# A change to a kernel

A Trainium2 kernel in raw Bass. Each change is traced through the code before it is run; then its result is given, and at the end why.

## The inputs

From the reference program:

~~~python
D_MODEL = 1024
BATCH = 1
SEQ = 256
DEPTH = 2
N_META = 16
D_RNN = D_MODEL
LRU_HEADS = 16
LRU_HEAD_DIM = D_RNN // LRU_HEADS
CONV_A = 4
LRU_C = 8.0
D_CONV = D_MODEL
CONV_B = 3
N_GROUPS = 4
EXPERTS_PER_GROUP = 8
N_EXPERTS = N_GROUPS * EXPERTS_PER_GROUP
TOP_K = 2
D_EXPERT = D_MODEL // 2
BLK = 128
N_MIXERS = 2
N_A_LAYERS = (DEPTH + 1) // 2
N_B_LAYERS = DEPTH // 2
ALPHA = (2.0 * DEPTH) ** 0.25
BETA = (8.0 * DEPTH) ** -0.25
LN_EPS = 1e-5
SSM_GROUP = 16
N_GROUPS_2 = D_MODEL // SSM_GROUP
SSM_STATE = 64
DT_MIN = 1e-3
DT_MAX = 1e-1
N_HEADS = 8
QK_NOPE = 128
QK_ROPE = 64
V_HEAD = 128
Q_LORA = 384
KV_LORA = 256
ROPE_THETA = 10000.0
Q_BLOCK = 128
SM_SCALE = (QK_NOPE + QK_ROPE) ** -0.5
NEG_INF = -1e30
D_FF = 4 * D_MODEL
N_A_LAYERS_2 = DEPTH // 2
N_B_LAYERS_2 = DEPTH - N_A_LAYERS_2
DN_ALPHA = (2 * DEPTH) ** 0.25
DN_BETA = (8 * DEPTH) ** -0.25
RMS_EPS = 1e-6
_drawn_inputs = setup_inputs
def setup_inputs(seed=0):
    out = dict(first_inputs(seed))
    for name, value in second_inputs(seed + 1).items():
        if name != "x":
            out[name + "_2"] = value
    return out
def setup_inputs(seed=0):
    import zlib
    import numpy as np
    out = dict(_drawn_inputs(seed))
    spreads = {}
    factors = {'lru_conv_b': 3.752,
     'lru_b_a': 8.0,
     'lru_b_i': 8.0,
     'moe_b_group': 8.0,
     'moe_b_expert': 7.02,
     'ssm_lam_re_2': 64.0,
     'ssm_lam_im_2': 45.768,
     'ssm_log_dt_2': 46.848,
     'ssm_b_re_2': 63.936,
     'ssm_b_im_2': 64.0,
     'ssm_c_re_2': 64.0,
     'ssm_c_im_2': 64.0,
     'kv_norm_g_2': 8.0,
     'q_norm_g_2': 8.0}
    for name, (base, spread) in spreads.items():
        noise = np.random.default_rng([zlib.crc32(name.encode()), seed]).standard_normal(out[name].shape)
        drawn = base * np.exp(spread * noise) if base else spread * noise
        out[name] = __import__('jax').numpy.asarray(drawn.astype(out[name].dtype))
    for name, factor in factors.items():
        out[name] = (out[name] * factor).astype(out[name].dtype)
    return out
~~~

## The kernel

This version passes the check below. Parts that the changes do not touch are left out, as marked.

~~~python
from contextlib import ExitStack
import math
import numpy as np
import concourse.bass as bass
from concourse import mybir
F32 = mybir.dt.float32
I32 = mybir.dt.int32
U32 = mybir.dt.uint32
ALU = mybir.AluOpType
ACT = mybir.ActivationFunctionType
AX = mybir.AxisListType
P = 128
D = 1024
DC = D // P
NMETA = 16
SEQ = 256
T = NMETA + SEQ
BLOCKS = [(0, NMETA), (NMETA, P), (NMETA + P, P)]
# ... lines 19 to 22 left out
NE = NG * EPG
DE = D // 2
CAP = 32
# ... lines 26 to 39 left out
NCH = SEQ // CHUNK
# ... lines 41 to 47 left out
HEADS, NOPE, ROPE, VH = 8, 128, 64, 128
QL, KVL = 384, 256
SM_SCALE = (NOPE + ROPE) ** -0.5
DFF = 4 * D
NPAIR = DFF // P // 2
BIG = 1.0e30
# ... lines 54 to 59 left out
def first_and_second_block(nc, a, out):
    tab_dram = nc.dram_tensor("s5_tables", [3, P, SLOT], F32).ap()
    ctx = ExitStack()
    with ctx:
        def sb(name, shape, dt=F32):
# ... lines 65 to 70 left out
        def share(kind, counts):
            total = 0
            for name, n in counts:
                shared[name], base[name] = kind, total
                total += n
        for kind in ("var", "sd", "normed"):
            share(kind, [(f"{n}_{kind}", len(b)) for n, b in ln_blocks.items()])
        for kind in ("turned", "hT"):
            share(kind, [(f"x_{kind}", 6)] + [(f"{n}_{kind}", 2 * len(b)) for n, b in ln_blocks.items()])
        share("mixed", [(f"{n}_mixed", len(b)) for n, b in ln_blocks.items() if n.startswith("mix")])
        share("piece", [(f"{n}_piece", 7 if n.startswith("mlp") else 1) for n in ln_blocks if not n.startswith("ffn")])
        share("products", [(f"{n}_products", 7) for n in ("s5", "mlp0", "mla", "mlp1")])
        share("sums", [(f"{n}_sums", k) for n, k in (("s5", 2), ("mlp0", 8), ("mla", 2), ("mlp1", 8))])
        for kind in ("gate_up", "silu", "hidT_ready", "down", "y_ready", "weights_in_slots", "combined"):
            share(kind, [(f"{kind}{l}", NE * (1 + (kind == "gate_up"))) for l in range(2)])
        share("one_hots", [(f"one_hots{l}", NGRP + 1) for l in range(2)])
        share("rows_picked", [(f"rows_picked{l}", NE) for l in range(2)])
        share("xT_ready", [(f"xT_ready{l}", NE + 1) for l in range(2)])
        for kind in ("logits", "choice", "ranks", "totals", "glog", "gexp", "vdiff", "vexp", "choices_ready",
                     "choices_turned", "choices_flat", "choices_spread", "spread_out", "rounds_known"):
            share(kind, [(f"{kind}{l}", 2 if kind in ("choice", "ranks") else 1) for l in range(2)])
        share("masked", [(f"masked{l}", 3 - l) for l in range(2)])
# ... lines 93 to 99 stand in the diff
        share("act_constants", [("lam_exp", 1), ("b_kept", 1), ("p_dt", 1), ("p_tanh", 1), ("p_sin", 4), ("rot_abs", 1), ("rot_ready", 3), ("s5_u_act", 2), ("glu_sig", 4), ("a_tab", 3),
                                ("latent_rms", 2), ("ckvT", 1), ("cqT_a", 2), ("cqT", 1)])
        share("pe_constants", [("par_turned", 1), ("mix0_left_mixed", 1), ("first_picked0", 1), ("gate_half0", 1), ("prep_turned", 23),
                               ("meta_combined", 1), ("mix1_left_mixed", 1), ("first_picked1", 1), ("gate_half1", 1), ("s5_spread", 2), ("s5_back", 2), ("ckv_turned", 1),
                               ("cq_turned", 1), ("qr_turned", 2), ("kr_turned", 1)])
        share("evacuated", [("lru_evac", 16), ("sc_copied", 12), ("s5_g", 2), ("glu_copied", GLU_UNITS)])
        share("left_ready", [("lru_z", 8), ("sc_z", 8), ("s5_y", 8), ("glu_done", 8), ("oT", 8)])
        share("meta_by_dve", [("meta_sum", 1), ("meta_square", 1), ("meta_normed", 1)])
        share("left_normed", [(f"{n}_left", 1) for n in ("mix0", "ffn0", "mix1", "ffn1", "mlp1")])
        share("taken", [("ffn0_taken", 2), ("ffn1_taken", 2)])
        share("gated", [("lru_conv", 8), ("sc_joined", 12), ("s5_rotated", DC), ("glu_joined", GLU_UNITS)])
        share("projected", [("lru_proj", 16), ("sc_unit", 12), ("glu_proj", 8)])
        share("projected_2", [("lru_gated", 8), ("s5_bu", DC), ("scores", 2 * HEADS)])
        share("projected_3", [("s5_summed", DC), ("weighed", HEADS)])
        sems = {}
        def S(name):
            name = shared.get(name, name)
            if name not in sems:
                sems[name] = nc.alloc_semaphore(name)
            return sems[name]
        def nth(name, count):
            return S(name), base.get(name, 0) + count
# ... lines 122 to 130 left out
        before = sb("before", [P, P])
# ... lines 132 to 151 left out
        ps = ctx.enter_context(nc.psum_tensor("ps", [P, 8, 512], F32))
# ... lines 153 to 183 left out
        for i, (n, c0) in enumerate((("lru_x0", D), ("lru_x1", D + 512), ("lru_y0", 0), ("lru_y1", 512))):
# ... lines 185 to 193 left out
        for hf in range(2):
            for i, (n, c0) in enumerate((("cg", D), ("v", 2 * D), ("bg", 0))):
# ... lines 196 to 219 left out
        place, turn, at = {}, {}, 0
# ... lines 221 to 224 left out
        def place_experts(l):
            six = [(at + j) % NSLOT for j in range(6)]
            sets = []
            for b in range(2):
# ... lines 229 to 231 left out
                sets.append({k: s[j] for j, k in enumerate(expert_order[l, b])})
# ... lines 233 to 243 left out
        for name, _, over in plan:
            if name.startswith("experts"):
                place_experts(int(name[-1]))
                at += NSLOT // 2
            else:
                s = at % NSLOT
# ... lines 250 to 252 left out
                at += 1
# ... lines 254 to 259 left out
        def region(start, *shape):
            n = 1
            for x in shape:
                n *= x
            v = work[:, start:start + n]
            if len(shape) == 2:
                return v.rearrange("p (a b) -> p a b", a=shape[0])
            if len(shape) == 3:
                return v.rearrange("p (a b c) -> p a b c", a=shape[0], b=shape[1])
            return v
        pair_bank = ((2, 6), (3, 7), (4, 0), (5, 1))
        def pair_part(j, first, n=1):
            bank, at = next((pair_bank[j % 4][i], row.index(first)) for i, row in enumerate(((2, 6, 1, 3), (4, 5, 7))) if first in row)
            return ps[:, bank, P * at:P * at + P * n]
# ... lines 274 to 276 left out
        def first_sums(p_):
            at = (2048, 5120)[p_] if p_ < 2 else 8192 + 4096 * (p_ % 2)
            return [region(at + 1024 * i, 4, 2, P) for i in range(3)]
# ... lines 280 to 296 left out
        def places_of(n, j):
# ... lines 298 to 307 left out
            return [work[:, at:at + 1024] for at in w], work[:, t:t + 1024]
# ... lines 309 to 331 left out
        TC = SEQ + CONV_B - 1
        HC = TC // 2
# ... lines 334 to 336 left out
        sc_a = region(0, 2, SEQ)
        sc_z = region(1300, DC, SEQ)
        sc_tok = [hT[:, :, NMETA - CONV_B + 1 + HC * b:NMETA - CONV_B + 1 + HC * b + HC] for b in range(2)]
        sc_s1, sc_s2, sc_s4 = (multi[:, 4 * HC * i:4 * HC * i + 4 * HC].rearrange("p (k n) -> p k n", k=4) for i in range(3))
        sc_s3 = sc_tok[1][:, 0:4]
# ... lines 342 to 347 left out
        def sc_sums(u):
            if u == 0:
                places = [work[:, 1812 + 512 * i:2324 + 512 * i] for i in range(3)]
            elif u % 2:
# ... lines 352 to 355 left out
        def sc_part(u, first, n=1):
# ... lines 357 to 359 left out
            at = HC * ((2, 6, 1) if first in (2, 6, 1) else (4, 5, 7)).index(first)
            return ps[:, bank, at:at + n * HC]
        def sc_factors(u, i):
            t1, t2, t4 = sc_sums(u)
            b11, t3, b21, b22 = sc_blocks(u)
            return {1: (b11, sc_tok[0][:, 0:4]), 2: (b21, sc_tok[0][:, 4:8]), 3: (b22, sc_s4), 4: (t4, sc_tok[1][:, 4:8]),
                    5: (t1, sc_s1), 6: (t2, sc_s2), 7: (t3, sc_s3)}[i]
# ... lines 367 to 411 left out
        s5_g = region(4096, DC, SEQ)
        s5_y = region(12288, DC, SEQ)
# ... lines 414 to 416 left out
        glu_val = [region(10752 + 512 * b, 2, SEQ) for b in range(2)]
        glu_gate = [region(11776, 2, SEQ), tmp_a[:, 512:1024].rearrange("p (e n) -> p e n", e=2)]
# ... lines 419 to 425 left out
        def glu_sums(u):
            at = (0, 1536, 6144, 7680)[u % 4]
            return [region(at + 512 * i, 4, P) for i in range(3)]
        def glu_factors(u, i):
            t1, t2, t4 = glu_sums(u)
            b11, t3, b21, b22 = glu_blocks(u)
            return {1: (b11, glu_tok[0][:, 0:4]), 2: (b21, glu_tok[0][:, 4:8]), 3: (b22, glu_s4), 4: (t4, glu_tok[1][:, 4:8]),
                    5: (t1, glu_s1), 6: (t2, glu_s2), 7: (t3, glu_s3)}[i]
        ff = region(0, DFF // P, SEQ)
        qnT = region(0, HEADS, SEQ)
        knT = region(2048, HEADS, SEQ)
        val = region(4096, 2, HEADS * VH)
        qrT = region(6144, HEADS // 2, SEQ)
        krT = region(7168, SEQ)
        def head_and_block(u):
            return 2 * (u // 4) + u % 2, u // 2 % 2
        def score_part(u, n):
            pair = u // 2
            at = SEQ * (pair // 2 % 2)
            return ps[:, (2 + 2 * (pair % 2) + u % 2) % 4, at:at + n]
        oT = region(8192, HEADS, SEQ)
        ckv = region(9472, 2, KVL + ROPE)
        cq = region(10112, 2, QL)
        ckvT = region(10880, KVL // P, SEQ)
        cqT = region(11392, QL // P, SEQ)
        cos_t = region(12160, 2, ROPE // 2)
        sin_t = region(12224, 2, ROPE // 2)
        ang = region(12288, 2, ROPE // 2)
        angk = region(12352, 2, ROPE // 2)
        qr_in = region(12416, HEADS, ROPE)
        qr_rot = region(12928, HEADS, ROPE)
        prob = [region(13568 + 256 * b, SEQ) for b in range(2)] + [region(12416 + 256 * b, SEQ) for b in range(2)]
        probT = [region(14080 + 256 * b, 2, P) for b in range(2)]
        sq_sum = region(14592, 64)
# ... lines 460 to 479 left out
        def _(sp):
# ... lines 481 to 483 left out
            def load_experts(l, name):
                w = {"gate": a["moe_w_gate"][l], "up": a["moe_w_up"][l], "down": a["moe_w_down"][l]}
                def load(e, kind):
# ... lines 487 to 493 left out
                    elif kind == "down":
# ... lines 495 to 527 left out
                for e in range(2, NE):
                    if e != EXTRA:
                        for kind in ("gate", "up", "down"):
                            if (e, kind) == (EARLY, "down"):
                                load(AHEAD, kind)
                            elif (e, kind) != (AHEAD, "down"):
# ... lines 534 to 561 left out
            for i, w in enumerate((a["lru_w_a"][0], a["lru_w_i"][0])):
# ... lines 563 to 581 left out
            for h, signal in enumerate((nth("mlp1_left", 1), nth("mlp1_normed", 2))):
                sp.wait_ge(*signal)
                c = slice(512 * h, 512 * h + 512)
                sp.dma_start(out[0, P:SEQ, c], hres[:, 2, c]).then_inc(S("stored"), 16)
            sp.wait_ge(*nth("stored", 48))
        @block.gpsimd
        def _(pool):
            step = [0]
            def link(ins):
                step[0] += 1
                ins.then_inc(S("pool_step"), 1)
                pool.wait_ge(*nth("pool_step", step[0]))
            link(nc.gpsimd.memset(ones[:, :], 1.0))
            nc.gpsimd.affine_select(out=before[:, :], in_=ones[:, :], compare_op=ALU.is_gt, fill=0.0,
# ... lines 596 to 625 left out
            def load_s5():
                for i, src in enumerate((a["ssm_lam_re_2"][0], a["ssm_lam_im_2"][0])):
                    pool.dma_start(pre[0:SG, i, :], src).then_inc(S("s5_loaded"), 16)
                pool.dma_start(pre[0:SG, 2, 0:1], a["ssm_log_dt_2"][0].rearrange("(g o) -> g o", o=1)).then_inc(S("s5_loaded"), 16)
                for i, src in enumerate((a["ssm_b_re_2"][0], a["ssm_b_im_2"][0])):
                    pool.dma_start(raw_b[:, i], src).then_inc(S("s5_loaded"), 16)
                for i, src in enumerate((a["ssm_c_re_2"][0], a["ssm_c_im_2"][0])):
                    pool.dma_start(s5_c[:, i], src.rearrange("(m q) c p -> (q c) m p", q=8)).then_inc(S("s5_loaded"), 16)
            broadcast_rows("mix0")
            pool.wait_ge(*nth("down0", EXTRA + 1))
            broadcast_rows("ffn0")
            load_s5()
            def sc_differences(u):
                b11, b12, b21, b22 = sc_blocks(u)
                t1, t2, t4 = sc_sums(u)
# ... lines 641 to 648 stand in the diff
                    link(nc.gpsimd.tensor_tensor(t1, b12, b11, ALU.subtract))
                    link(nc.gpsimd.tensor_tensor(t2, b22, t1, ALU.subtract))
                    nc.gpsimd.tensor_tensor(t4, b21, t2, ALU.subtract)
                else:
                    nc.gpsimd.tensor_tensor(t1, b12, b11, ALU.subtract).then_inc(S("sc_diff"), 1)
                nc.gpsimd.tensor_tensor(b12, b22, b12, ALU.subtract).then_inc(S("sc_diff"), 1)
            sc_differences(0)
            sc_differences(1)
            pool.wait_ge(*nth("maps_ready", 1))
            for t, (at_, n) in enumerate(((13124, 2048), (4884, SLOT), (8980, SLOT))):
# ... lines 659 to 698 left out
        def _(pe):
            def transposes(n, blocks, hold, only=None, bank=0, left=None, between=None):
                for i, b in enumerate(blocks):
# ... lines 702 to 706 left out
                    elif hold:
# ... lines 708 to 728 left out
            def project_part(name, c, bank, at, t0, n):
                w = slot_view(name, DC, 512)
                for k in range(DC):
                    mm = pe.matmul(ps[:, bank, at:at + n], w[:, k, P * c:P * c + P], hT[:, k, t0:t0 + n],
# ... lines 733 to 780 left out
            def rows_by_products(n, ready, first=4, order=((1, 0), (2, 0), (1, 1), (2, 1), (6, 0), (5, 0), (6, 1), (5, 1))):
                for i, j in order + ((3, 0), (3, 1), (7, 0), (7, 1), (4, 0), (4, 1)):
# ... lines 783 to 792 left out
                    elif i == 7:
# ... lines 794 to 806 left out
            def pair(g):
# ... lines 808 to 817 left out
            def dispatch(blocks, bank):
                for k in range(DC):
                    at = CAP * k
                    for i, b in enumerate(blocks):
                        m = BLOCKS[b][1]
                        mm = pe.matmul(ps[:, bank, at:at + CAP], hres[0:m, b, k:D:DC],
                                       one_hot[0:m, i, 0:CAP], start=(i == 0), stop=(i == len(blocks) - 1), skip_group_check=True)
                return mm
            def pick_rows(l, blocks, e):
                for i, b in enumerate(blocks):
# ... lines 828 to 833 left out
            def combine_rows(l, w, y, first):
                for b in (1, 2):
                    t0 = BLOCKS[b][0] - (0 if l == 0 else NMETA)
                    for q in range(4):
                        r = slice(32 * q, 32 * q + 32)
                        mm = pe.matmul(ps[:, q, SEQ * (b - 1):SEQ * b], w[r, t0:t0 + P], y[r, :],
# ... lines 840 to 846 left out
            def s5_turns(n):
# ... lines 848 to 854 left out
                elif n <= 4:
# ... lines 856 to 861 left out
                elif n <= 6:
# ... lines 863 to 866 left out
                elif n <= 8:
# ... lines 868 to 872 left out
                elif n == 9:
                    pe.wait_ge(*nth("s5_same", 1))
                    mm = pe.matmul(ps[:, 6, 0:ST], spread_ch, skip_in, start=True, stop=True)
                elif n <= 11:
# ... lines 877 to 881 left out
                elif n <= 14:
# ... lines 883 to 890 left out
            def keep_busy(n):
                for _ in range(n):
                    pe.matmul(ps[:, 5, 0:288], before[:, :], w_route[:, 1, :, :].rearrange("p k n -> p (k n)"), start=True, stop=True)
            def moe(l):
# ... lines 895 to 922 left out
                def running_ranks(out_, o, w):
                    for d_ in range(nb):
                        mm = pe.matmul(out_[:, w * d_:w * nb], (before if d_ == 0 else ones)[:, :], o[:, 0:w * (nb - d_)],
                                       start=(d_ == 0), stop=(d_ == nb - 1), skip_group_check=True)
# ... lines 927 to 931 left out
                for h in range(2):
                    for i, b in enumerate(blocks):
# ... lines 934 to 947 left out
                def turn_choices():
                    pe.wait_ge(*nth(f"choices_ready{l}", 1))
                    pe.wait_ge(*nth(f"rounds_known{l}", 1))
                    for i, b in enumerate(blocks):
                        m = BLOCKS[b][1]
                        at = BLOCKS[b][0] - (0 if l == 0 else NMETA)
                        mm = pe.transpose(ps[0:4, 7, at:at + m], choices[0:m, i, :], ident[0:m, 0:m])
                    mm.then_inc(S(f"choices_turned{l}"), 1)
                def spread_choices():
                    nt = T if l == 0 else SEQ
# ... lines 958 to 961 left out
                def keep_rows(b):
                    for q in range(4):
                        pe.matmul(ps[:, q, SEQ * (b - 1):SEQ * b], alphas, hres[:, b, 2 * P * q:2 * P * q + 2 * P],
                                  start=False, stop=False, skip_group_check=True)
                def weigh_in(e):
# ... lines 967 to 972 left out
                    elif l == 0:
# ... lines 974 to 977 left out
                for e in range(NE):
# ... lines 979 to 987 left out
                    else:
                        pe.wait_ge(loaded[gate_], (expert_turn[l, e, "gate"] + 1) * 16)
                        gu = pair(gate_)
# ... lines 991 to 999 left out
                    elif e not in (EARLY, NE - 1):
# ... lines 1001 to 1032 left out
                    elif e == EXTRA:
# ... lines 1034 to 1061 left out
                with pe.If(rounds > 1):
                    pe.wait_ge(*nth(f"y_ready{l}", NE))
                    with pe.Fori(1, rounds) as r:
                        with pe.Fori(0, NE) as e:
# ... lines 1066 to 1070 left out
                            gate_up(xT[0], 4, pair(0)).then_inc(S(f"more_gate_up{l}"), 1)
# ... lines 1072 to 1084 left out
            def lru_gates(m):
# ... lines 1086 to 1088 left out
                for i in range(2):
                    for j in range(2):
                        h = slice(64 * j, 64 * j + 64)
# ... lines 1092 to 1150 left out
            def sc_product(u, i):
                w, x = sc_factors(u, i)
                for k in range(4):
                    mm = pe.matmul(sc_part(u, i), w[:, k, :], x[:, k, :], start=(k == 0), stop=(k == 3), skip_group_check=True)
                return mm
            def sc_rest(u, products):
                for i in products:
                    if i == 3 and u >= 1:
                        pe.wait_ge(*nth("sc_copied", u))
                    mm = sc_product(u, i)
                mm.then_inc(S("sc_unit"), 1)
# ... lines 1162 to 1169 left out
            pe.wait_ge(*nth("ffn0_hT", 2))
            pe.wait_ge(*nth("meta_normed", 1))
            for u in range(3):
                slot_wait(pe, f"sc_{('cg', 'v', 'bg')[u]}0")
                if u == 1:
                    pe.wait_ge(*nth("ffn0_taken", 2))
                for i in (1, 2):
                    sc_product(u, i)
            transposes("ffn0", [1, 2], "ffn0_normed", bank=6, only=1)
            pe.wait_ge(*nth("ffn0_hT", 4))
# ... lines 1180 to 1188 stand in the diff
                if u % 6 < 3:
                    slot_wait(pe, f"sc_{('cg', 'v', 'bg')[u % 3]}{u // 6}")
                pe.wait_ge(*nth("sc_joined", u - 2))
                for i in (1, 2):
                    sc_product(u, i)
                sc_weights_wait(u)
                sc_rest(u, (6, 5, 7, 4, 3))
            pe.wait_ge(*nth("sc_joined", SC_UNITS - 2))
            rows_out("mix1", [1, 2], ["sc_out0", "sc_out1"], sc_z, NMETA, "sc_z")
            moe(1)
# ... lines 1199 to 1201 left out
            halves = (slice(0, 64), slice(64, 128))
            def s5_inputs(i):
                pe.wait_ge(*nth("ffn1_hT", 2 * i + 2))
                for k in range(CHUNK):
                    for q in range(4):
                        r = slice(32 * q, 32 * q + 32)
                        mm = pe.matmul(ps[:, 4 * i + q, 0:SEQ].rearrange("p (m c) -> p m c", m=DC), pick_ch[r, k, :],
# ... lines 1209 to 1229 left out
            def s5_far(g):
# ... lines 1231 to 1233 left out
                for t in range(4):
                    s = 4 * g + t
                    for term, (i, q) in enumerate(((0, q1[:, 0]), (1, q1[:, 1]), (0, q2[:, 1]), (1, q2[:, 0]))):
# ... lines 1237 to 1240 left out
            def s5_back(h):
# ... lines 1242 to 1246 left out
                for k in range(CHUNK):
                    for q in range(4):
                        mm = pe.matmul(ps[32 * q:32 * q + 32, bank + k // 2, SEQ * (k % 2):SEQ * (k % 2) + SEQ].rearrange("p (m c) -> p m c", m=4),
# ... lines 1250 to 1288 left out
            pe.wait_ge(*nth("glu_tokens", 1))
# ... lines 1290 to 1306 left out
            def ff_first(layer, before_):
# ... lines 1308 to 1318 left out
                pe.wait_ge(*nth(f"ff_tokens{layer}", 1))
# ... lines 1320 to 1378 left out
            wkv = slot_view("kv_b", 2, HEADS * (NOPE + VH)).rearrange("p k (h n) -> p k h n", h=HEADS)
            for h in range(HEADS):
                for k in range(2):
                    mm = pe.matmul(ps[:, 2 + h // 2, SEQ * (h % 2):SEQ * (h % 2) + SEQ], wkv[:, k, h, 0:NOPE], ckvT[:, k, :],
# ... lines 1383 to 1424 left out
            for h in range(HEADS):
                name = f"q_b{h // 4}"
                if h == HEADS - 2:
                    rope_turned()
                w = slot_view(name, 3, 768).rearrange("p k (h n) -> p k h n", h=4)
                if h % 2 == 0:
                    pe.wait_ge(*nth("keys_out", h // 2 + 1))
                for k in range(3):
                    mm = pe.matmul(ps[:, 2 + h // 2, SEQ * (h % 2):SEQ * (h % 2) + SEQ], w[:, k, h % 4, 0:NOPE], cqT[:, k, :],
                                   start=(k == 0), stop=(k == 2), skip_group_check=True)
                if h % 2:
                    mm.then_inc(S("queries"), 1)
            pe.wait_ge(*nth("attn_left", 1))
            def two_scores(u):
                h, b = head_and_block(u)
                if u >= 8:
                    pe.wait_ge(*nth("score_max", u - 6))
                n = P * (b + 1)
                for i in range(2):
                    pe.matmul(score_part(u + i, n), qnT[:, h + i, P * b:P * b + P], knT[:, h + i, 0:n], start=True, stop=False,
                              skip_group_check=True)
                for i in range(2):
                    r = slice(64 * i, 64 * i + 64)
                    pe.matmul(score_part(u + i, n), qrT[r, h // 2, P * b:P * b + P], krT[r, 0:n], start=False, stop=True,
                              skip_group_check=True).then_inc(S("scores"), 1)
            def turn(u):
                b = head_and_block(u)[1]
                pe.wait_ge(*nth("prob_normed", u + 1))
                if u >= 2:
                    pe.wait_ge(*nth("probT", u - 1))
                for c in range(b + 1):
                    mm = pe.transpose(ps[:, 4 + u % 2, P * c:P * c + P], prob[u % 4][:, P * c:P * c + P], ident[:, :])
                mm.then_inc(S("prob_turned"), 1)
            def weigh(u):
                h, b = head_and_block(u)
                pe.wait_ge(*nth("probT", u + 1))
                if h >= 2 and b == 0:
                    pe.wait_ge(*nth("oT", h - 1))
                for c in range(b + 1):
                    mm = pe.matmul(ps[:, 6 + h % 2, P * b:P * b + P], val[:, c, VH * h:VH * h + VH], probT[u % 2][:, c, :],
# ... lines 1465 to 1473 stand in the diff
                    weigh(u - 4)
            rows_by_products("mla", "oT")
            mlp(1, "mla")
        @block.scalar
        def _(act):
            A = nc.scalar.activation
            step = [0]
            def link(ins):
                step[0] += 1
                ins.then_inc(S("act_step"), 1)
                act.wait_ge(*nth("act_step", step[0]))
            def meta_sd():
                act.wait_ge(*nth("meta_squared", 1))
                A(meta_acc[:, 2, :], ps[:, 5, 0:NTAIL], ACT.Sqrt, scale=1.0 / D, bias=eps_t[:, 0:1]).then_inc(S("meta_sd"), 1)
            def evac_turned(n, blocks, bank=0, only=None, between=None):
                for i, b in enumerate(blocks):
# ... lines 1490 to 1503 left out
            def deviations(n, only=None):
                for i, b in enumerate(ln_blocks[n]):
# ... lines 1506 to 1509 left out
                    A(mean_var[0:m, i, 2:3], mean_var[0:m, i, 1:2], ACT.Sqrt, bias=eps_t[0:m, 0:1]).then_inc(S(f"{n}_sd"), 1)
            def s5_constants(e):
                if e == 8:
                    act.wait_ge(*nth("s5_loaded", 16 * 7))
                    A(raw_b[:, 2], raw_b[:, 0], ACT.Copy).then_inc(S("b_kept"), 1)
                    A(pre[0:SG, 2, 1:2], pre[0:SG, 2, 0:1], ACT.Exp).then_inc(S("p_dt"), 1)
# ... lines 1516 to 1518 left out
                    A(pre[0:SG, 8, :], pre[0:SG, 7, :], ACT.Sin, scale=0.5).then_inc(S("p_sin"), 1)
# ... lines 1520 to 1522 left out
                    A(pre[0:SG, 10, :], pre[0:SG, 10, :], ACT.Sin, scale=-1.0, bias=eps_t[0:SG, 1:2]).then_inc(S("p_sin"), 1)
                for n in TURNS_AT.get(e, ()):
# ... lines 1525 to 1528 left out
                    if 7 <= n <= 8:
                        act.wait_ge(*nth("prep_turned", n + 1))
                        A(c_states[n - 7], ps[:, 6, :].rearrange("p (s c) -> p s c", c=SC), ACT.Copy, scale=(1.0, -1.0)[n - 7])\
# ... lines 1532 to 1542 left out
            def rotations(e):
                if e == 12:
# ... lines 1545 to 1547 left out
                    A(s5_cos, s5_cos, ACT.Sin, scale=-2 * PI_IN, bias=eps_t[:, 1:2]).then_inc(S("rot_ready"), 1)
                if e == 13:
                    A(s5_sines[:, 0], s5_sines[:, 1], ACT.Sin, scale=2 * PI_IN).then_inc(S("rot_ready"), 1)
                    act.wait_ge(*nth("rot_ready", 2))
                    A(s5_sines[:, 1], s5_sines[:, 1], ACT.Sin, scale=-2 * PI_IN).then_inc(S("rot_ready"), 1)
            def s5_inputs_out(i):
                u_of = s5_u.rearrange("p (m q) c -> p q m c", q=4)
                act.wait_ge(*nth("s5_spread", i + 1))
                A(u_of[:, 0:2, :, 32 * i:32 * i + 32], ps[:, 4 * i:4 * i + 2, 0:SEQ].rearrange("p q (m c) -> p q m c", m=DC), ACT.Copy)\
                    .then_inc(S("s5_u_act"), 1)
            def moe(l):
                blocks = moe_blocks[l]
                nb = len(blocks)
                nt = T if l == 0 else SEQ
# ... lines 1562 to 1573 left out
                A(rt[:, 16:16 + 4 * nb], rt[:, 0:4 * nb], ACT.Exp).then_inc(S(f"gexp{l}"), 1)
                act.wait_ge(*nth(f"vdiff{l}", 1))
                A(rt[:, 36:36 + nb], rt[:, 32:32 + nb], ACT.Exp).then_inc(S(f"vexp{l}"), 1)
# ... lines 1577 to 1615 left out
            A(soft[:, 1, :], soft[:, 0, :], ACT.Exp, scale=-1.0).then_inc(S("lam_exp"), 1)
            def lru_gate_act(m):
                act.wait_ge(*nth("lru_gated", m + 1))
                A(lru_r[:, m, :], ps[:, m % 2, 0:T], ACT.Sigmoid, bias=par[:, m, 5:6]).then_inc(S("act_r"), 1)
                A(lru_i[:, m, :], ps[:, 6 + m % 2, 0:T], ACT.Sigmoid, bias=par[:, m, 6:7]).then_inc(S("lru_sig"), 1)
                act.wait_ge(*nth("act_r", m + 1))
                A(lru_r[:, m, :], lru_r[:, m, :], ACT.Tanh, scale=soft[:, 4, m:m + 1]).then_inc(S("lru_tanh"), 1)
# ... lines 1623 to 1649 left out
            for g in range(DC + 1):
                if g < DC:
                    act.wait_ge(*nth("s5_summed", g + 1))
                    A(s5_yr[:, 4 * g:4 * g + 4, :], ps[:, 2 + g % 3, 0:SEQ].rearrange("p (t c) -> p t c", t=4), ACT.Copy).then_inc(S("s5_y"), 1)
# ... lines 1654 to 1684 left out
            A(cos_t, angk, ACT.Sin, scale=-1.0, bias=eps_t[:, 1:2]).then_inc(S("a_tab"), 1)
            for b in range(2):
                for i, (bank, n, full, dst) in enumerate(((2, KVL, KVL + ROPE, ckv), (4, QL, QL, cq))):
                    act.wait_ge(*nth("latent", 2 * b + i + 1))
                    A(dst[:, b, :], ps[:, bank + b, 0:full], ACT.Copy).then_inc(S("latent_out"), 1)
                    A(val[:, 0, 0:n], ps[:, bank + b, 0:n], ACT.Square, accum_out=sq_sum[:, 2 * i + b:2 * i + b + 1])\
                        .then_inc(S("latent_sq"), 1)
                    act.wait_ge(*nth("latent_sq", 2 * b + i + 1))
                    if b == 1:
                        A(sq_sum[:, 4 + 2 * i:6 + 2 * i], sq_sum[:, 2 * i:2 * i + 2], ACT.Sqrt, scale=1.0 / n, bias=eps_t[:, 2:3])\
# ... lines 1695 to 1705 left out
            def qr_evac():
# ... lines 1707 to 1711 left out
                A(krT, ps[:, 7, 0:SEQ], ACT.Copy).then_inc(S("queries_out"), 1)
# ... lines 1713 to 1719 left out
            for u in range(2 * HEADS + 5):
                if 3 <= u < 2 * HEADS + 3:
                    v = u - 3
                    n = head_and_block(v)[1] + 1
                    act.wait_ge(*nth("prob_turned", v + 1))
                    A(probT[v % 2][:, 0:n, :], ps[:, 4 + v % 2, 0:P * n].rearrange("p (c n) -> p c n", n=P), ACT.Copy).then_inc(S("probT"), 1)
                if u >= 7 and u % 4 in (3, 0):
                    h = 2 * ((u - 7) // 4) + (u % 4 == 0)
                    act.wait_ge(*nth("weighed", h + 1))
                    A(oT[:, h, :], ps[:, 6 + h % 2, 0:SEQ], ACT.Copy).then_inc(S("oT"), 1)
# ... lines 1730 to 1736 stand in the diff
        @block.vector
        def _(dve):
            V = nc.vector
            step = [0]
            def link(ins):
                step[0] += 1
                ins.then_inc(S("dve_step"), 1)
                dve.wait_ge(*nth("dve_step", step[0]))
            def statistics(n, i, b):
                m = BLOCKS[b][1]
# ... lines 1747 to 1750 left out
            def normalised(n, i, b):
# ... lines 1752 to 1760 left out
                if n in ("mix0", "mix1", "mlp1") and b == 2:
                    for h in range(2):
                        c = slice(512 * h, 512 * h + 512)
# ... lines 1764 to 1768 left out
            def piece_sums(n, j, ready):
                b11, b12, b21, b22 = (quarter_of(n, j, h, n0) for h in range(2) for n0 in range(2))
                a11, a12, a21, a22 = (tokens_of(n, j, h, b) for b in range(2) for h in range(2))
# ... lines 1772 to 1780 left out
                V.tensor_tensor(s3, a11, a21, ALU.subtract)
                link(V.tensor_tensor(s1, a21, a22, ALU.add))
# ... lines 1783 to 1785 left out
                link(V.tensor_tensor(s2, s1, a11, ALU.subtract))
# ... lines 1787 to 1797 left out
            def piece_tokens(n, j, ready):
                a11, a12, a21, a22 = (tokens_of(n, j, h, b) for b in range(2) for h in range(2))
                s1, s2, s3, s4 = token_sums(n, j)
                dve.wait_ge(*nth(*ready))
                V.tensor_tensor(s3, a11, a21, ALU.subtract)
                link(V.tensor_tensor(s1, a21, a22, ALU.add))
                link(V.tensor_tensor(s2, s1, a11, ALU.subtract))
# ... lines 1805 to 1814 left out
            def mix_norm(n):
                blocks = ln_blocks[n]
                for i, b in enumerate(blocks):
# ... lines 1818 to 1827 left out
                for h, signal in enumerate((nth(f"{n}_left_mixed", 1), nth(f"{n}_mixed", i + 1))):
                    c = slice(512 * h, 512 * h + 512)
# ... lines 1830 to 1845 left out
            def next_one_hots(l, g):
# ... lines 1847 to 1849 left out
                one_hots(l, slice(0, P))
            def slot_weights(l, e):
                nt = T if l == 0 else SEQ
                w, u, at = weights_t[e % 2][:, 0:nt], weights_u[:, 0:nt], slot_ids[:, e:e + 1]
# ... lines 1854 to 1857 left out
                V.scalar_tensor_tensor(out=w, in0=spread[:, 0, 0:nt], scalar=at, in1=spread[:, 2, 0:nt], op0=ALU.is_equal, op1=ALU.mult)
                link(V.scalar_tensor_tensor(out=u, in0=spread[:, 1, 0:nt], scalar=at, in1=spread[:, 3, 0:nt],
# ... lines 1860 to 1874 left out
            def route(l):
                nb = len(moe_blocks[l])
                rt = tmp_a[:, :]
                def v3(t, at, w):
                    return t[:, at:at + nb * w].rearrange("p (b w) -> p b w", b=nb)
                def both_of(t, at, w):
                    return t[:, at:at + 2 * nb * w].rearrange("p (k b w) -> p k b w", k=2, b=nb)
# ... lines 1882 to 1885 left out
                first, far, leads = (rt[:, at:at + nb] for at in (64, 68, 84))
                cmax, nround, fl = rt[:, 96:97], rt[:, 97:98], rt[:, 100:108]
                ix, rk, p2 = (rt[:, at:at + 2 * nb] for at in (112, 120, 128))
# ... lines 1889 to 1909 left out
                link(V.tensor_reduce(gm, lo[:, :, 0:NG], AX.X, ALU.max))
# ... lines 1911 to 1915 left out
                rest = slice(nb - 2, nb)
# ... lines 1917 to 1927 left out
                link(V.tensor_reduce(gidx, pen, AX.X, ALU.max))
                link(V.tensor_tensor(pen, down_from(NG), wide(gidx, NG), ALU.not_equal))
                for j in range(nb):
                    V.scalar_tensor_tensor(out=em[:, j].rearrange("p (g e) -> p g e", g=NG),
                                           in0=pen[:, j].unsqueeze(2).to_broadcast([P, NG, EPG]), scalar=-BIG,
# ... lines 1933 to 1950 left out
                link(V.tensor_reduce(x1, at_least[:, 0], AX.X, ALU.max))
# ... lines 1952 to 1957 left out
                link(V.tensor_reduce(x2, at_least[:, 1], AX.X, ALU.max))
# ... lines 1959 to 1962 left out
                link(V.tensor_reduce(gsum, gexp, AX.X, ALU.add))
# ... lines 1964 to 1974 left out
                link(V.tensor_reduce(rk, picked.rearrange("p k b e -> p (k b) e"), AX.X, ALU.add))
                link(V.tensor_tensor(cmp8, wide(rk, MAX_ROUNDS - 1, 2 * nb),
                                     marks[:, :].unsqueeze(1).to_broadcast([P, 2 * nb, MAX_ROUNDS - 1]), ALU.is_ge))
                link(V.tensor_reduce(p2, cmp8, AX.X, ALU.add))
# ... lines 1979 to 1981 left out
                one_hots(l, slice(CAP, P))
                V.tensor_copy(choices[:, 0:nb, 0:2], slots_left[:, 0:nb, :]).then_inc(S(f"choices_ready{l}"), 1)
                dve.wait_ge(*nth(f"totals{l}", 1))
                link(V.tensor_reduce(cmax, ps[:, 7, P:P + 32], AX.X, ALU.max))
                link(V.tensor_scalar(fl, marks[:, :], cmax, None, ALU.is_lt))
                link(V.tensor_reduce(nround, fl, AX.X, ALU.add))
# ... lines 1988 to 2032 left out
            def prep_powers():
                dve.wait_ge(*nth("prep_turned", 1))
                for h in range(2):
                    r = slice(64 * h, 64 * h + 64)
# ... lines 2037 to 2079 left out
            def prep_output(k):
# ... lines 2081 to 2085 left out
                for i, (x, y, op) in enumerate(((re, im, ALU.add), (im, re, ALU.subtract))):
# ... lines 2087 to 2095 left out
            def s5_constants(e):
# ... lines 2097 to 2100 left out
                for n in TURNS_AT.get(e, ()):
                    if n == 0:
                        prep_powers()
                    elif n in (5, 6):
# ... lines 2105 to 2107 left out
                    elif n == 9:
# ... lines 2109 to 2111 left out
                    elif n in (10, 11):
                        dve.wait_ge(*nth("prep_turned", n + 1))
                        for h in range(2):
                            r = slice(64 * h, 64 * h + 64)
# ... lines 2116 to 2175 left out
            def moe(l):
# ... lines 2177 to 2202 left out
                with dve.If(rounds > 1):
                    nb, nt = len(blocks), T if l == 0 else SEQ
                    w, u, at = weights_t[0][:, 0:nt], weights_u[:, 0:nt], slot_ids[:, NE:NE + 1]
                    dve.wait_ge(*nth(f"combined{l}", NE))
                    V.tensor_scalar(slots_left[:, 0:nb, :], slots_left[:, 0:nb, :], float(-P), None, ALU.add)
                    V.tensor_scalar(at, slot_ids[:, 0:1], float(ROUND_ROWS), None, ALU.add).then_inc(S(f"more_at{l}"), 1)
                    with dve.Fori(1, rounds) as r:
                        with dve.Fori(0, NE) as e:
# ... lines 2211 to 2220 left out
                            V.scalar_tensor_tensor(out=w, in0=spread[:, 0, 0:nt], scalar=at, in1=spread[:, 2, 0:nt],
                                                   op0=ALU.is_equal, op1=ALU.mult)
                            V.scalar_tensor_tensor(out=u, in0=spread[:, 1, 0:nt], scalar=at, in1=spread[:, 3, 0:nt],
# ... lines 2224 to 2237 left out
                            V.tensor_scalar(at, at, float(CAP), None, ALU.add).then_inc(S(f"more_at{l}"), 1)
                            dve.wait_ge(*nth(f"more_combined{l}", n + 1))
                dve.end_ifs()
                def meta_rows():
                    x_ = meta_x.rearrange("p (q h) t -> p h q t", h=2)
                    tail = slice(NMETA - NTAIL, NMETA)
# ... lines 2244 to 2249 left out
                    V.tensor_reduce(meta_acc[:, 0, :], meta_x.rearrange("p c t -> p t c"), AX.X, ALU.add).then_inc(S("meta_sum"), 1)
                over_d = lambda t: t.unsqueeze(1).to_broadcast([P, DC, NTAIL])
                def meta_deviations():
# ... lines 2253 to 2256 left out
                    V.tensor_reduce(meta_acc[:, 1, :], meta_x.rearrange("p c t -> p t c"), AX.X, ALU.add).then_inc(S("meta_square"), 1)
# ... lines 2258 to 2265 left out
                for i, b in enumerate((1, 2)):
                    x, sums = tmps[i % 2], ps[:, 0:4, SEQ * i:SEQ * i + SEQ]
# ... lines 2268 to 2273 left out
                    elif i == 0:
# ... lines 2275 to 2282 left out
                    if i == 0:
                        for h in range(2):
                            c = slice(512 * h, 512 * h + 512)
# ... lines 2286 to 2297 left out
            for q in range(4):
                r = slice(32 * q, 32 * q + 32)
# ... lines 2300 to 2306 left out
            link(V.tensor_reduce(slot_ids[:, NE:NE + 1], quarter[:, 4:8], AX.X, ALU.add))
# ... lines 2308 to 2363 left out
            V.tensor_scalar(quad_sum, iota_e[:, 0:NMETA], slot_ids[:, NE:NE + 1], None, ALU.is_equal).then_inc(S("quad_sum"), 1)
            dve.wait_ge(*nth("lru_sqrt", 1))
            for m in range(DC):
                lru_scan(m)
                if m == 3:
                    for c in range(4):
                        lru_out(c)
            for m in range(4, DC):
                lru_out(m)
            moe(0)
# ... lines 2374 to 2382 stand in the diff
                b21, b22 = sc_blocks(u)[2:]
                dve.wait_ge(*nth("sc_diff", 2 * u))
                link(V.tensor_tensor(t2, b22, t1, ALU.subtract))
                V.tensor_tensor(t4, b21, t2, ALU.subtract).then_inc(S("sc_weights"), 1)
            def sc_joined(u):
                two_ = lambda t: t.rearrange("p (a n) -> p a n", a=2)
                one = lambda t: t.unsqueeze(1).to_broadcast([P, 2, HC])
                both = sc_join[u % 3]
                dve.wait_ge(*nth("sc_copied", u + 1))
                link(V.tensor_tensor(two_(both[:, 0, :]), one(sc_p1[u % 2]), two_(sc_part(u, 2, 2)), ALU.add))
# ... lines 2393 to 2395 left out
            def sc_gates(j):
                dve.wait_ge(*nth("sc_joined", 3 * j + 2))
                link(V.tensor_tensor(sc_cv, sc_cv, sc_cg, ALU.mult))
                for c in range(2):
                    ins = V.tensor_scalar(sc_a[:, c], sc_cv[:, c, 0:SEQ], par[:, 2 * j + c, 8:9], None, ALU.mult)
                for k in range(1, CONV_B):
                    link(ins)
                    for c in range(2):
                        ins = V.scalar_tensor_tensor(out=sc_a[:, c], in0=sc_cv[:, c, k:k + SEQ], scalar=par[:, 2 * j + c, 8 + k:9 + k],
# ... lines 2405 to 2407 left out
            sc_tokens()
# ... lines 2409 to 2421 left out
            for i in range(2):
                dve.wait_ge(*nth("s5_spread", i + 1))
                V.tensor_copy(u_of[:, 2:4, :, 32 * i:32 * i + 32], ps[:, 4 * i + 2:4 * i + 4, 0:SEQ].rearrange("p q (m c) -> p q m c", m=DC))\
# ... lines 2425 to 2455 left out
            def glu_tokens():
                a11, a12, a22 = glu_tok[0][:, 0:4], glu_tok[0][:, 4:8], glu_tok[1][:, 4:8]
                dve.wait_ge(*nth("s5_g", 2))
                link(V.tensor_tensor(glu_s1, glu_s3, a22, ALU.add))
                V.tensor_tensor(glu_s3, a11, glu_s3, ALU.subtract)
                link(V.tensor_tensor(glu_s2, glu_s1, a11, ALU.subtract))
                V.tensor_tensor(glu_s4, a12, glu_s2, ALU.subtract).then_inc(S("glu_tokens"), 1)
# ... lines 2463 to 2485 left out
            glu_tokens()
            glu_weights(3)
            for u in range(GLU_UNITS):
# ... lines 2489 to 2491 left out
                elif u == 4:
                    piece_sums("s5", 0, ("glu_done", 4))
                elif u == 6:
# ... lines 2495 to 2544 left out
            def first_tokens(layer, before_):
                a11, a12, a22 = hT_b[0][:, 0:4], hT_b[0][:, 4:8], hT_b[1][:, 4:8]
                dve.wait_ge(*nth(f"{before_}_hT", 4))
                link(V.tensor_tensor(ff_s1, ff_s3, a22, ALU.add))
                V.tensor_tensor(ff_s3, a11, ff_s3, ALU.subtract)
                link(V.tensor_tensor(ff_s2, ff_s1, a11, ALU.subtract))
                V.tensor_tensor(ff_s4, a12, ff_s2, ALU.subtract).then_inc(S(f"ff_tokens{layer}"), 1)
# ... lines 2552 to 2564 left out
            def mlp(layer, before_):
                first_tokens(layer, before_)
                first_weights(layer, 2)
                for j in range(NPAIR):
# ... lines 2569 to 2571 left out
                    elif j % 2 and 5 <= j < 12:
                        first_weights(layer, (j + 3) // 2)
                    elif j in (13, 15):
# ... lines 2575 to 2603 left out
            def latent_norm(i):
# ... lines 2605 to 2607 left out
                link(V.reciprocal(sq_sum[:, 8 + 2 * i:10 + 2 * i], sq_sum[:, 4 + 2 * i:6 + 2 * i]))
                for b in range(2):
                    V.scalar_tensor_tensor(out=x[:, b, 0:n], in0=x[:, b, 0:n], scalar=sq_sum[:, 8 + 2 * i + b:9 + 2 * i + b],
# ... lines 2611 to 2621 left out
            for b in range(2):
                dve.wait_ge(*nth("q_rope", b + 1))
                src = ps[:, (7, 0)[b], :].rearrange("p (h n) -> p h n", h=HEADS)
                rotate(src, qr_rot_b[b], HEADS, b).then_inc(S("q_rotated"), 1)
                dve.wait_ge(*nth("q_rotated", b + 1))
            for j in range(2):
                weights_ahead(j)
            dve.wait_ge(*nth("attn_left", 1))
            def mask_and_max(u):
                b = head_and_block(u)[1]
                n = P * (b + 1)
# ... lines 2633 to 2653 stand in the diff
                if u < 2 * HEADS:
                    mask_and_max(u)
            dve.wait_ge(*nth("weighed", HEADS))
            piece_sums("mla", 0, ("oT", 4))
            piece_sums("mla", 1, ("oT", HEADS))
            first_weights(1, 0)
            product_norm("mla")
            first_weights(1, 1)
            mlp(1, "mla")
def kernel(**inputs):
# ... lines 2664 to 2676 left out
    out = nc.dram_tensor("out_0", (1, SEQ, D), F32, kind="ExternalOutput").ap()
# ... lines 2678 to 2680 left out
~~~

## The check

Each version is built for the chip and then run in the instruction-level simulator with its race detector on. The run must end, and the outputs must be finite and agree with the reference within bounds. A version can fail by a data race, a semaphore race, a deadlock, NaN or inf, wrong values, a read of memory that it has not written, or a refusal by the build. The simulator fills memory that was never written with NaN and refuses most reads of bytes that still belong to an earlier tile.

## Change 1, to the kernel above

~~~diff
--- before.py
+++ after.py
@@ -93,7 +93,7 @@
         for kind in ("ff_pair", "ff_copied", "ff_sq"):
             share(kind, [(f"{kind}{l}", NPAIR) for l in range(2)])
         share("ff_weights", [("sc_weights", SC_UNITS - 1), ("glu_weights", GLU_UNITS)] + [(f"ff_weights{l}", 8) for l in range(2)])
-        share("ff_tokens", [("sc_tokens", 1), ("glu_tokens", 1)] + [(f"ff_tokens{l}", 1) for l in range(2)])
+        share("ff_tokens", [("sc_tokens", 4), ("glu_tokens", 1)] + [(f"ff_tokens{l}", 1) for l in range(2)])
         share("dve_constants", [("par_ready", 1), ("lam", 1), ("soft", 1), ("p_half", 1), ("p_theta", 1), ("s5_coef", 1),
                                 ("s5_x", 4), ("s5_same", 1), ("s5_shift", 1), ("s5_d", 1), ("maps_ready", 1),
                                 ("rot_turns", 1), ("sel_ready", 1), ("s5_u_dve", 2), ("angles", 1)])
@@ -641,8 +641,10 @@
                 slot_wait(pool, f"sc_{('cg', 'v', 'bg')[u % 3]}{u // 6}")
                 if u == 0:
                     pool.wait_ge(*nth("meta_normed", 1))
-                elif u <= 2:
+                elif u == 1:
                     pool.wait_ge(*nth("ffn0_normed", u))
+                elif u == 2:
+                    pool.wait_ge(*nth("sc_tokens", 4))
                 else:
                     pool.wait_ge(*nth("sc_unit", u - 1))
                 if u == 0:
@@ -1180,9 +1182,13 @@
             for u in range(2):
                 sc_weights_wait(u)
                 sc_product(u, 4)
-            pe.wait_ge(*nth("sc_tokens", 1))
+            for step, i in enumerate((5, 7)):
+                pe.wait_ge(*nth("sc_tokens", step + 1))
+                for u in range(2):
+                    sc_product(u, i)
+            pe.wait_ge(*nth("sc_tokens", 4))
             for u in range(2):
-                sc_rest(u, (6, 5, 7, 3))
+                sc_rest(u, (6, 3))
             sc_weights_wait(2)
             sc_rest(2, (6, 5, 7, 4, 3))
             for u in range(3, SC_UNITS):
@@ -1465,9 +1471,10 @@
                                    start=(c == 0), stop=(c == b), skip_group_check=True)
                 if b == 1:
                     mm.then_inc(S("weighed"), 1)
+            two_scores(0)
             for u in range(2 * HEADS + 4):
-                if u < 2 * HEADS and u % 2 == 0:
-                    two_scores(u)
+                if u < 2 * HEADS - 2 and u % 2 == 0:
+                    two_scores(u + 2)
                 if 3 <= u < 2 * HEADS + 3:
                     turn(u - 3)
                 if u >= 4:
@@ -1730,7 +1737,7 @@
                 if u < 2 * HEADS:
                     n = P * (head_and_block(u)[1] + 1)
                     act.wait_ge(*nth("score_max", u + 1))
-                    A(prob[u % 4][:, 0:n], prob[u % 4][:, 0:n], ACT.Exp, bias=sq_sum[:, 16 + u:17 + u], scale=1.0,
+                    A(prob[u % 4][:, 0:n], prob[u % 4][:, 0:n], ACT.Exp, bias=sq_sum[:, 16 + u:17 + u], scale=-1.0,
                       accum_out=sq_sum[:, 32 + u:33 + u]).then_inc(S("prob_exp"), 1)
             mlp(1, "mla")
             deviations("mlp1")
@@ -2374,9 +2381,11 @@
             def sc_tokens():
                 a11, a12, a22 = sc_tok[0][:, 0:4], sc_tok[0][:, 4:8], sc_tok[1][:, 4:8]
                 dve.wait_ge(*nth("ffn0_hT", 4))
-                link(V.tensor_tensor(sc_s1, sc_s3, a22, ALU.add))
-                V.tensor_tensor(sc_s3, a11, sc_s3, ALU.subtract)
-                link(V.tensor_tensor(sc_s2, sc_s1, a11, ALU.subtract))
+                V.tensor_tensor(sc_s1, sc_s3, a22, ALU.add).then_inc(S("sc_tokens"), 1)
+                dve.wait_ge(*nth("sc_tokens", 1))
+                V.tensor_tensor(sc_s3, a11, sc_s3, ALU.subtract).then_inc(S("sc_tokens"), 1)
+                V.tensor_tensor(sc_s2, sc_s1, a11, ALU.subtract).then_inc(S("sc_tokens"), 1)
+                dve.wait_ge(*nth("sc_tokens", 3))
                 V.tensor_tensor(sc_s4, a12, sc_s2, ALU.subtract).then_inc(S("sc_tokens"), 1)
             def sc_weights(u):
                 t1, t2, t4 = sc_sums(u)
@@ -2633,21 +2642,18 @@
                 dve.wait_ge(*nth("scores", u + 1))
                 if u >= 4:
                     dve.wait_ge(*nth("prob_turned", u - 3))
-                x = prob[u % 4]
-                sc = score_part(u, n)
-                d_ = slice(P * b, P * b + P)
-                if b == 1:
-                    V.tensor_scalar(x[:, 0:P], sc[:, 0:P], SM_SCALE, None, ALU.mult)
-                link(V.scalar_tensor_tensor(out=x[:, d_], in0=sc[:, d_], scalar=SM_SCALE, in1=causal, op0=ALU.mult, op1=ALU.add))
-                V.tensor_reduce(sq_sum[:, 16 + u:17 + u], x[:, 0:n], AX.X, ALU.max, negate=True).then_inc(S("score_max"), 1)
+                V.tensor_tensor_reduce(out=prob[u % 4][:, 0:n], in0=score_part(u, n), in1=mask[:, SEQ - n:SEQ], scale=-SM_SCALE,
+                                       scalar=3.0e38, op0=ALU.add, op1=ALU.min, accum_out=sq_sum[:, 16 + u:17 + u])\
+                    .then_inc(S("score_max"), 1)
             def normalise(u):
                 b = head_and_block(u)[1]
                 n = P * (b + 1)
                 dve.wait_ge(*nth("prob_exp", u + 1))
                 link(V.reciprocal(sq_sum[:, 32 + u:33 + u], sq_sum[:, 32 + u:33 + u]))
                 V.tensor_scalar(prob[u % 4][:, 0:n], prob[u % 4][:, 0:n], sq_sum[:, 32 + u:33 + u], None, ALU.mult).then_inc(S("prob_normed"), 1)
-            causal = region(12416 + 512, P)
-            link(V.tensor_scalar(causal, before[:, :], -BIG, None, ALU.mult))
+            mask = region(12416 + 512, SEQ)
+            V.memset(mask[:, 0:P], 0.0)
+            link(V.tensor_scalar(mask[:, P:SEQ], before[:, :], -BIG, None, ALU.mult))
             for u in range(2 * HEADS + 2):
                 if 2 <= u:
                     normalise(u - 2)
~~~

### Trace

1. The diff, hunk by hunk.
- Hunk 1: `sc_tokens` reserves 4 counts of the shared `ff_tokens` semaphore instead of 1.
- Hunk 2 (Pool): `sc_differences(2)` waits on `sc_tokens` 4 instead of `ffn0_normed` 2.
- Hunk 3 (PE): products 5 and 7 of units 0 and 1 move ahead, behind `sc_tokens` 1 and 2; 6 and 3 follow `sc_tokens` 4.
- Hunk 4 (PE): `two_scores` is issued one pair earlier; PSUM banks 0 to 3, `scores`, `score_max`.
- Hunk 5 (ACT): the Exp scale becomes -1.0.
- Hunk 6 (DVE): three more increments of `sc_tokens` and two waits on it replace two `link`s.
- Hunk 7 (DVE): one `tensor_tensor_reduce` replaces three instructions; `mask` of 256 columns replaces `causal` of 128.

2. Counts. The bases become 0, 4, 5, 6: `glu_tokens` 1 is value 5, `ff_tokens0` 6, `ff_tokens1` 7. DVE adds 4, then 1, 1, 1 in `glu_tokens` and `first_tokens`. The values match, and all printed increments come from DVE.

3. DVE token sums. `s1 = s3 + a22` gives 1, and `dve.wait_ge(*nth("sc_tokens", 1))` guards both the overwrite of `sc_s3` and the read of `sc_s1`. The s3 and s2 instructions give 2 and 3. The wait for 3 guards the read of `sc_s2` by the s4 instruction, which gives 4. Can value 2 be met by s2 instead of s3? Both sit on DVE, whose queue the Trainium skill, "PSUM — Partial Sum Buffer", states is strict FIFO. That statement concerns queue order; on it, s3 supplies value 2.

4. PE products. Product 5 reads `(t1, sc_s1)` after value 1, product 7 reads `(t3, sc_s3)` after value 2, products 6 and 3 read `sc_s2` and `sc_s4` after value 4. The weight sides t1 and b12 are behind `sc_weights_wait(u)`, which precedes them as before; its body is left out. Each product is its own group, `start=(k == 0)` to `stop=(k == 3)`, finished before the next begins. A later start clears bits only, so reordering loses no sum. `sc_rest` still increments `sc_unit` once per unit, on the last matmul, and matmuls complete in order. The banks of `sc_part` are left out; products 5 and 7 were already unguarded by `sc_copied`, which stays on product 3.

5. Pool wait. Is `sc_tokens` 4 at least as late as `ffn0_normed` 2? `sc_tokens()` runs on DVE after `ffn0_hT` 4, which follows `transposes("ffn0", [1, 2], "ffn0_normed", bank=6, only=1)`, the transposes held on the second normed block. The hold lines are left out, but the call names that chain. Is there a cycle? Inside `sc_tokens()`, value 4 needs only `ffn0_hT` 4 from the other engines; what DVE waits for just before the call is left out. On PE, nothing before those transposes waits on `sc_diff`: products 1 and 2 use b11 and b21 directly. The later wait likely has no path back.

6. Score banks. `score_part(u)`: bank `(2 + 2*(pair%2) + u%2) % 4`, column `256*(pair//2 % 2)`.
- Units 0, 1: banks 2, 3, column 0.
- Units 2, 3: banks 0, 1, column 0.
- Units 4, 5: banks 2, 3, column 256.
- Units 6, 7: banks 0, 1, column 256.
- Units 8, 9: banks 2, 3, column 0.
Each bank is reused every four units, alternating halves.

7. Guards on those banks. The only wait in `two_scores` is `if u >= 8: pe.wait_ge(*nth("score_max", u - 6))`. For u = 8 that is value 2: units 0 and 1, the earlier owners of the same bytes. It covers addresses. It does not cover units 4 and 5, which are read from the other half of the same banks.

8. Old order on PE. Trips: u=0 scores(0); u=2 scores(2); u=3 `turn(0)`; u=4 scores(4), turn(1), weigh(0); u=5 turn(2); u=6 scores(6). `turn(0)` waits `prob_normed` 1. DVE runs mask(0), mask(1), normalise(0): value 1 follows the reads of units 0 and 1. So scores(4), writing banks 2 and 3, stood behind both reads of those banks. Likewise turn(2) waits `prob_normed` 3, issued at DVE trip 4 after mask(2) and mask(3), before scores(6). The turns were the bank guard.

9. New order on PE. `two_scores(0)`; u=0 scores(2); u=1 nothing; u=2 scores(4); u=3 turn(0); u=4 scores(6), turn(1). Between scores(0) and scores(4) PE has no wait: 2 and 4 are below 8. Scores(4) writes bank 2, columns 256 to 383 (h=2, b=0, n=128), and bank 3 likewise. DVE mask(0) needs only `scores` 1 and reads bank 2, columns 0 to 127; mask(1) reads bank 3. Does anything order the matmuls of scores(4) against those reads? DVE waits only on scores(0); PE waits on nothing from DVE. They are unordered, on all 128 partitions. The Trainium skill, "PSUM — Partial Sum Buffer", states that a TensorE write and a VectorE read on one bank and quadrant collide even at disjoint columns. This is a bank conflict. In time, mask(0) starts while PE is working through the eight matmuls of scores(2) and scores(4).

10. Later trips. Scores(6) at u=4 follows turn(0) only, which covers mask(0) and mask(1); mask(2) and mask(3) read banks 0 and 1, which scores(6) writes. Scores(8) at u=6 follows turn(2), covering masks 0 to 3, but masks 4 and 5 read banks 2 and 3. The last, scores(14) at u=12, follows turn(8), covering masks up to 9, and `score_max` 8; masks 10 and 11 share banks 0 and 1. The conflict repeats on every pair. No deadlock arises: `score_max` u-6 is produced from earlier scores.

11. Mask place. `mask` spans `work` 12928 to 13183. `prob[2]` is 12416 to 12671, `prob[3]` 12672 to 12927, `prob[0]` starts at 13568. No overlap with those. The range lies inside `qr_rot` (12928 to 13439), as `causal` did; both writes follow `attn_left` 1, whose producer is left out. The memset carries no increment; the `link` on the following instruction stands before the first read, one DVE instruction later.

12. Arithmetic. For b=0 the slice is `mask[:, 128:256]`, the causal block; for b=1 it is zeros then the causal block. The output is `(score + mask) * -SM_SCALE`, masked entries about +7.2e28, finite. The minimum, seeded at 3.0e38, is minus the scaled maximum. Exp with scale -1 and that bias gives exp(scaled score minus maximum); masked entries give 0. The accumulator column `16 + u` is unchanged. Operands: one PSUM input, one SBUF input, fp32, legal for DVE. On `tensor_tensor_reduce` itself the Trainium skill does not say.

13. Weighing. The token, Pool and arithmetic changes close on printed lines. The fault is step 9: the matmuls of `two_scores(4)` into banks 2 and 3 have no semaphore path to `mask_and_max(0)` and `(1)`, on any schedule, and the pattern recurs. Lesser risks are a refusal of the new instruction at build and a complaint about value 2 of `sc_tokens`, which would come earlier but rests on nothing printed. The forecast is a data race as a PSUM bank conflict; a pass would need the detector to track bytes only.

Verdict before the run: it fails with a data race (chance of passing: 24 in 100).

### Result

The version failed with a data race.

~~~text
PsumBankConflict: PSUM bank conflict (core 0): DVE READ(ps) and the earlier PE WRITE(ps) both use PSUM bank 2, partitions 0-31, and nothing orders them: the earlier instruction is PE instruction #6932 and engine DVE is only synchronized with PE instructions through #6926.
Prior Instruction I-9148 :  PE Matmult out=[dt.float32@ps_set+1280:[[4096, 128], [1, 128]]] in=[dt.float32@work_set+2560:[[16384, 128], [1, 128]], dt.float32@work_set+512:[[16384, 128], [1, 128]]] start_tensor_calc=True stop_tensor_calc=False tile_size=(128, 128) tile_position=(0, 0) 
Current Instruction I-13824 : DVE TENSOR_TENSOR_REDUCE_ADD_MIN wait:S[projected_2]>=17 out=[dt.float32@work_set+13568:[[16384, 128], [1, 128]], dt.float32@work_set+14608:[[16384, 128], [1, 1]]] in=[dt.float32@ps_set+1024:[[4096, 128], [1, 128]], dt.float32@work_set+13056:[[16384, 128], [1, 128]], 300000000000000000000000000000000000000, -0.07216878364870322] isa_opcode=174 verify=True op_name=TENSOR_TENSOR_REDUCE_ADD_MIN rd1_en=True subdim=0 shape=CustomDveShape.TTSS imm2=0.0 row=1 perf_max=0 stateful=False 
~~~

## Trying a fix

Step 9 found this fault: PE #6932, the `two_scores(4)` matmul at `ps_set+1280` (bank 2, column 256), is unordered with DVE I-13824, `mask_and_max(0)` at `ps_set+1024`; DVE knows PE only through #6926. The guard in `two_scores` must count the last readers of the bank, `score_max` u - 2, from u = 4 on, which also mends step 10's pairs.

~~~diff
--- before.py
+++ after.py
@@ -1444,6 +1444,6 @@
             def two_scores(u):
                 h, b = head_and_block(u)
-                if u >= 8:
-                    pe.wait_ge(*nth("score_max", u - 6))
+                if u >= 4:
+                    pe.wait_ge(*nth("score_max", u - 2))
                 n = P * (b + 1)
                 for i in range(2):
~~~

Scores(4) now follows masks 0 and 1, scores(6) masks 2 and 3, scores(8) masks 4 and 5, so every bank is free before its next write. The risk is a cycle: at trip u PE waits for mask u - 1, which needs scores already issued and turns only up to u - 5, while PE has issued turns up to u - 4. None closes. What remains is the new reduction's values and left-out lines. Chance of passing: 88 in 100.

The patched version passed the check.

The pass confirms that the wait on `score_max` u - 2 orders the score writes of banks 0 to 3 after the reads, and that no cycle forms; the patched version was not run on a chip. It cures the fault and keeps `two_scores(u + 2)` at trip u. It gives up the overlap of a pair's matmuls with the maxima read from the same banks, and what stands behind them in PE's queue waits too: `turn(u - 3)` at trip u now follows `mask_and_max(u - 1)`. No hunk was tested alone.

## Why change 1 failed

The rule is in the Trainium skill, "PSUM — Partial Sum Buffer": accesses by two engines must be ordered by bank and quadrant, not by address. Before the change the turns protected these lines: `turn(0)` waits for `prob_normed` 1, which follows the reads of units 0 and 1. On a chip, an overlap in time gives `PSUM_COLLISION`, status 1004, and mostly wrong data read.

The trace in hindsight. Step 9 decided it, with steps 7 and 8 showing the lost guard. Step 10 says "The conflict repeats on every pair": it holds for six of eight pairs, u = 4, 6, 8, 10, 12, 14; `two_scores(0)` and `two_scores(2)` follow no score read of their banks. Steps 4, 5 and 11 rested on left-out lines: `sc_weights_wait`, the banks of `sc_part`, the hold in `transposes`, the producer of `attn_left`. Both doubts of step 13 are settled for the check: `tensor_tensor_reduce` built, and the patched version passes with the wait on `sc_tokens` 2.

To carry over. When matmuls are issued earlier in a PE loop, list the waits they now overtake, and check that every other engine's read or write of the same PSUM bank and 32-partition quadrant, at whatever columns, is still ordered against the matmuls' writes.
